# A change to a kernel

A Trainium2 kernel in raw Bass. Each change is traced through the code before it is run; then its result is given, and at the end why.

## The inputs

From the reference program:

~~~python
D_MODEL = 1024
BATCH = 1
SEQ = 512
DEPTH = 1
PLE_DIM = 256
EPS = 1e-6
GLA_HEADS = 4
GLA_DK = D_MODEL // 2 // GLA_HEADS
GLA_DV = D_MODEL // GLA_HEADS
GLA_RANK = 16
GLA_TAU = 16.0
GLA_CHUNK = 64
GLA_QK_W = GLA_HEADS * GLA_DK
GLA_V_W = GLA_HEADS * GLA_DV
ATT_GROUPS = ((128, 1), (512, 4), (2048, 16))
ATT_HEADS_PER_GROUP = 4
ATT_HEAD_DIM = 128
N_ATT_GROUPS = len(ATT_GROUPS)
N_ATT_HEADS = N_ATT_GROUPS * ATT_HEADS_PER_GROUP
ATT_W = ATT_HEADS_PER_GROUP * ATT_HEAD_DIM
ATT_BLOCK = 128
REL_BUCKETS = 32
REL_MAX_DIST = 2048
D_FF = 4 * D_MODEL
NEG_INF = -1e30
SPLIT_SIZES = (GLA_QK_W, GLA_QK_W, GLA_V_W, GLA_V_W, GLA_RANK,
               N_ATT_GROUPS * 3 * ATT_W, 2 * D_MODEL)
IN_COLS = sum(SPLIT_SIZES)
DEPTH_2 = 2
CHUNK = 64
A_HEADS = 4
A_WIDTH = D_MODEL
A_HEAD_DIM = A_WIDTH // A_HEADS
CONV_WIDTH = 4
B_HEADS = 8
B_WIDTH = D_MODEL
B_HEAD_DIM = B_WIDTH // B_HEADS
SB_BLOCK = 128
POOL_WINDOWS = (2, 4, 8, 16)
C_GROUPS = len(POOL_WINDOWS)
def setup_inputs(seed=0):
    out = dict(first_inputs(seed))
    for name, value in second_inputs(seed + 1).items():
        if name != "x":
            out[name + "_2"] = value
    return out
def setup_inputs(seed=0):
    import zlib
    import numpy as np
    out = dict(_drawn_inputs(seed))
    spreads = {}
    factors = {'ln1': 2.82,
     'b_a': 2.754,
     'gla_gn': 5.937,
     'ln3': 200.0,
     'post_norm_g_2': 2.889,
     'bias_i_2': 64.0,
     'head_norm_g_2': 4.201,
     'ln2': 7.067,
     'p': 3.075,
     'w_pp': 3.098,
     'w_pg': 4.45}
    for name, (base, spread) in spreads.items():
        noise = np.random.default_rng([zlib.crc32(name.encode()), seed]).standard_normal(out[name].shape)
        drawn = base * np.exp(spread * noise) if base else spread * noise
        out[name] = __import__('jax').numpy.asarray(drawn.astype(out[name].dtype))
    for name, factor in factors.items():
        out[name] = (out[name] * factor).astype(out[name].dtype)
    return out
~~~

## The kernel

This version passes the check below. Parts that the changes do not touch are left out, as marked.

~~~python
from contextlib import ExitStack
import numpy as np
import concourse.bass as bass
from concourse import mybir
F32 = mybir.dt.float32
F32R = mybir.dt.float32r
U32 = mybir.dt.uint32
ACT = mybir.ActivationFunctionType
ALU = mybir.AluOpType
AX = mybir.AxisListType.X
P = 128
SEQ = 512
MT = SEQ // P
D = 1024
KD = D // P
NCOL = 512
RING = 8
EPS = 1e-6
NEG = -1e30
GLA_HEADS, GLA_DK, GLA_DV, GLA_RANK, GLA_TAU, CHUNK = 4, 128, 256, 16, 16.0, 64
NCH = SEQ // CHUNK
ATT_HEADS, HD = 4, 128
ATT_GROUPS = ((128, 1), (512, 4), (2048, 16))
# ... lines 24 to 29 stand in the diff
C_WIDTH = 2 * D
DIAG = (3 * P - 1, 2 * P - 1, 2 * P - 1)
DIAG_AT = (0, DIAG[0], DIAG[0] + DIAG[1])
KEYS = (2 * P, P, P)
REPS = P // ATT_HEADS
def bucket_one_hot():
    out = np.zeros((REL_BUCKETS + 1, sum(DIAG)), np.float32)
    half = REL_BUCKETS // 2
    for g, (window, dil) in enumerate(ATT_GROUPS):
        for e in range(DIAG[g]):
            steps = (2 * P - 1 - e) if g == 0 else (P - 1 - e)
            ok = 0 <= steps <= P if g < 2 else steps >= 0 and steps % 4 == 0
            row = REL_BUCKETS
            if ok:
                dist = steps * (1 if g == 0 else 4)
                far = half + int(np.int32(
                    np.log(np.float32(max(dist, 1)) / half) / np.log(REL_MAX_DIST / half) * (REL_BUCKETS - half)))
                row = dist if dist < half else min(far, REL_BUCKETS - 1)
            out[row, DIAG_AT[g] + e] = 1.0
    return out
def pool_edges():
    t = np.arange(POOL_PAD) + 1
    return np.stack([w / np.minimum(t, w) for w in POOL_WINDOWS]).astype(np.float32)
class Slab:
    def __init__(self, name, sources, banks):
        self.name, self.sources, self.banks = name, sources, banks
        self.n = len(sources)
    def phys(self, c):
        return c % 4
def plan_slabs(W):
    slabs = []
    def slab(name, w, col, row=0, rows=D, banks=MT):
        slabs.append(Slab(name, [w[row + k * P:row + (k + 1) * P, col:col + NCOL] for k in range(rows // P)], banks))
# ... lines 63 to 77 left out
        for which in range(2):
# ... lines 79 to 91 left out
    def down(g):
        for i in range(2):
            slab("mlp_down", W["w_mlp2"], i * NCOL, row=g * NCOL, rows=NCOL)
# ... lines 95 to 104 left out
    at_b = at_if + 2 * LSTM_HEADS
    slabs.append(Slab("lstm_if", narrow(w_ab, at_if), 1))
    for at, name in enumerate(("lstm_q", "lstm_k", "lstm_v")):
        for i in range(2):
            slab(name, w_ab, at * D + i * NCOL)
    slabs.append(Slab("lstm_core", [], MT * LSTM_HEADS))
    for at, name in enumerate(("lstm_o", "lstm_z")):
# ... lines 112 to 114 left out
        for at, name in enumerate(("sb_q", "sb_k", "sb_v")):
# ... lines 116 to 119 left out
    for i in range(2):
        slab("even_out1", W["w_out_ab_2"], i * NCOL, row=D)
# ... lines 122 to 125 left out
    def pool_mix(g):
        slab("pool_mix", W["pool_w_2"], 0, row=g * NCOL, rows=NCOL)
# ... lines 128 to 134 left out
    for i in range(2):
        slab("odd_out1", W["w_out_c_2"], i * NCOL, row=D)
    first = bank0 = used0 = 0
    filled = [0] * 4
    for at, s in enumerate(slabs):
        s.at, s.first, s.bank0, s.used0, s.end = at, first, bank0, used0, bank0 + s.banks
# ... lines 141 to 149 left out
def two_blocks(nc, W, out):
    slabs = plan_slabs(W)
    by_name = {}
    for s in slabs:
        by_name.setdefault(s.name, []).append(s)
    blocks = [(s, j) for s in slabs for j in range(s.n)]
    n_blocks = len(blocks)
    ctx = ExitStack()
    with ctx:
        def sb(name, shape, dt=F32):
            return ctx.enter_context(nc.sbuf_tensor(name, shape, dt))
        def sem(name):
            return ctx.enter_context(nc.semaphore(name))
        w_raw = sb("w_raw", [P, RING, NCOL])
        w_hi = sb("w_hi", [P, RING, NCOL], F32R)
        w_lo = sb("w_lo", [P, RING, NCOL], F32R)
        act_hi = sb("act_hi", [P, KD, SEQ], F32R)
        act_lo = sb("act_lo", [P, KD, SEQ], F32R)
        aux0_at = nc.sbuf_base
        aux0_hi = sb("aux0_hi", [P, 4, SEQ], F32R)
        aux0_lo = sb("aux0_lo", [P, 4, SEQ], F32R)
        x = sb("x", [P, MT, D])
        ARENA = 22560
        arena_at = nc.sbuf_base
        arena = sb("arena", [P, ARENA])
        AUX1_AT = 18432
        ident = sb("ident", [P, P])
        chunk_ok = sb("chunk_ok", [P, P])
# ... lines 178 to 184 stand in the diff
        root = sb("root", [P, 16])
        rstd = sb("rstd", [P, 16])
        scale = sb("scale", [P, MT])
        att_negmax = sb("att_negmax", [P, 48])
        att_sum = sb("att_sum", [P, 48])
        att_tmp = sb("att_tmp", [P, 48])
        att_coef = sb("att_coef", [P, 48])
        decay = sb("decay", [P, 32])
        lstm_cols = sb("lstm_cols", [P, 48])
        lstm_den = sb("lstm_den", [P, 16])
        lstm_m = sb("lstm_m", [LSTM_HEADS, MT + 1])
        lstm_dec = sb("lstm_dec", [LSTM_HEADS, MT])
        lstm_b = sb("lstm_b", [LSTM_HEADS, 2])
        edges = sb("edges", [P, len(POOL_WINDOWS), POOL_PAD])
        proj = ctx.enter_context(nc.psum_tensor("proj", [P, 4, 512], F32))
        work = ctx.enter_context(nc.psum_tensor("work", [P, 4, 512], F32))
        def view(at, *shape):
            n = int(np.prod(shape))
            assert at + n <= ARENA, (at, shape)
            v = arena[:, at:at + n]
            names = "abc"[:len(shape)]
            if len(shape) == 1:
                return v
            return v.rearrange(f"p ({' '.join(names)}) -> p {' '.join(names)}", **{c: k for c, k in zip(names, shape)})
        aux1_hi = nc.alloc_sbuf_tensor_at("aux1_hi", [P, 4, SEQ], F32R, offset=arena_at + 4 * AUX1_AT)
        early = nc.alloc_sbuf_tensor_at("early", [P, 2 * 4 * SEQ], F32, offset=aux0_at)
        diag_rows = early[:, 0:sum(DIAG)]
        gla_silu = early[:].rearrange("p (m c) -> p m c", m=MT)
        aux1_lo = nc.alloc_sbuf_tensor_at("aux1_lo", [P, 4, SEQ], F32R, offset=arena_at + 4 * (AUX1_AT + 4 * SEQ))
        rows1, rows2 = view(0, P), view(P, P)
# ... lines 215 to 220 stand in the diff
        scaled_x = view(16384, MT, D - DIAG_TILES * P)
        scaled_x1 = view(18432, MT, D - DIAG_TILES * P)
        gla_o = view(0, MT, D)
        q_dec, k_in, k_out = view(4096, 4, SEQ), view(6144, 4, SEQ), view(8192, 4, SEQ)
        gla_b, k_tok = view(10240, 4, SEQ), view(10240, 4, SEQ)
        gla_v = view(12288, MT, D)
        gate_l1, gate_min = view(12288, 4, SEQ), view(14336, 4, SEQ)
        gla_state = view(16384, 2, GLA_HEADS, GLA_DV)
        reset, w_a2, gla_a = view(18432, SEQ), view(18944, SEQ), view(19456, SEQ)
        gla_att = view(18432, 4, SEQ)
        bias = [view(20480, 4, KEYS[0]), view(21504, 4, KEYS[1]), view(22016, 4, KEYS[2])]
        att_p = [view(4096, 4, 4 * KEYS[0]), view(8192, 4, 4 * KEYS[1]), view(10240, 4, 4 * KEYS[2])]
        att_q, att_k = view(12288, 4, SEQ), view(14336, 4, SEQ)
        att_v = [view(12288, MT, SEQ), view(14336, MT, SEQ), view(16384, MT, SEQ)]
        att_pt = [view(18432, 7 * P), view(19328, 4 * P), view(19840, 4 * P)]
        lse_rows, lse_max = view(18432, 3, SEQ), view(19968, SEQ)
        att_o = view(20480, 4, SEQ)
        mix = view(4096, 16, SEQ)
        relu, relu_sq = view(0, 2, SEQ), view(1024, 2, SEQ)
        ple_pp, ple_in, ple_sig = view(0, MT, D), view(4096, MT, PLE), view(5120, 2, SEQ)
        ln_f_row = view(8192, D)
        lstm_q, lstm_k = view(0, KD, SEQ), view(4096, KD, SEQ)
        conv_raw = view(8192, 4, SEQ)
        lstm_v, k_wa = view(8192, MT, LSTM_HEADS * (LSTM_HD + 1)), view(12304, MT, D)
        lstm_c = view(16400, 2 * LSTM_HEADS, LSTM_HD + 1)
# ... lines 246 to 252 stand in the diff
        sb_q, sb_k = [view(8192, 4, SEQ), view(4096, 4, SEQ)], [view(10240, 4, SEQ), view(6144, 4, SEQ)]
        sb_v, sb_o = [view(12288, MT, SEQ), view(14336, MT, SEQ)], view(0, MT, D)
        sb_l, sb_at = view(16384, 2, SEQ), view(17408, 2, SEQ)
        sb_gate = view(12288, MT, SEQ)
        y, y_gain = view(8192, MT, D), view(0, MT, D)
        post_row = [view(16384, D), view(17408, D)]
        odd_z = view(0, 16, SEQ)
        PADDED = POOL_PAD + SEQ
        pool_raw, pool_sum, pooled = view(8192, 4, PADDED), view(10304, 2, PADDED), view(12800, 4, SEQ)
        diag_dram = [nc.dram_tensor(f"bias_diag{g}", (4, P * DIAG[g]), F32, kind="Internal") for g in range(3)]
        LN1, LN2, LN3, PRE, GN, HN, BA, PS, CONV_AT = 0, 8, 16, 24, 40, 48, 56, 60, 76
        params_loaded, x_loaded = sem("params_loaded"), [sem(f"x_loaded{m}") for m in range(MT)]
        consts_ready = sem("consts_ready")
        raw_loaded = [sem(f"raw_loaded{j}") for j in range(RING)]
        hi_ready, lo_ready = sem("hi_ready"), sem("lo_ready")
        block_used = sem("block_used")
        proj_full, proj_free = sem("proj_full"), sem("proj_free")
        act_hi_ready, act_ready = sem("act_hi_ready"), sem("act_ready")
        aux_hi_ready, aux_ready = sem("aux_hi_ready"), sem("aux_ready")
        turned = sem("turned")
        vec_step, act_step, pool_step = sem("vec_step"), sem("act_step"), sem("pool_step")
        cols_full, cols_ready = sem("cols_full"), sem("cols_ready")
        rel_ready, diag_full, diag_copied = sem("rel_ready"), sem("diag_full"), sem("diag_copied")
        diag_spilled = [sem(f"diag_spilled{g}") for g in range(3)]
        bias_loaded = sem("bias_loaded")
        sums_ready, sums_added, root_ready = sem("sums_ready"), sem("sums_added"), sem("root_ready")
        sums2_ready, sums2_added, root2_ready = sem("sums2_ready"), sem("sums2_added"), sem("root2_ready")
        head_root_ready, scaled, x_scaled = sem("head_root_ready"), sem("scaled"), sem("x_scaled")
        x_gain_ready, scale_ready, y_added = sem("x_gain_ready"), sem("scale_ready"), sem("y_added")
        x_final, x_half = sem("x_final"), sem("x_half")
        gate_full, gate_l1_ready, gate_done = sem("gate_full"), sem("gate_l1_ready"), sem("gate_done")
        gla_exp, gla_rest = sem("gla_exp"), sem("gla_rest")
        ktok_full, ktok_ready = sem("ktok_full"), sem("ktok_ready")
        gla_att_full, gla_att_ready = sem("gla_att_full"), sem("gla_att_ready")
        gla_upd_full, gla_state_ready = sem("gla_upd_full"), sem("gla_state_ready")
        gla_o_full, gla_o_copied, gla_gated = sem("gla_o_full"), sem("gla_o_copied"), sem("gla_gated")
        logits_full, biased, max_ready, exp_ready = sem("logits_full"), sem("biased"), sem("max_ready"), sem("exp_ready")
        log_ready, lse_ready, lse_full = sem("log_ready"), sem("lse_ready"), sem("lse_full")
        lse_shifted, lse_exp, share_ready, share_full = sem("lse_shifted"), sem("lse_exp"), sem("share_ready"), sem("share_full")
        p_scaled, pt_full, pv_done, att_o_copied = sem("p_scaled"), sem("pt_full"), sem("pv_done"), sem("att_o_copied")
        pt_copied = [sem(f"pt_copied{g}") for g in range(3)]
        mix_ready = sem("mix_ready")
        squared = sem("squared")
        ple_loaded, ple_done = sem("ple_loaded"), sem("ple_done")
# ... lines 297 to 302 stand in the diff
        w_masked, w_ready, s_ready, q_inter = sem("w_masked"), sem("w_ready"), sem("s_ready"), sem("q_inter")
        lstm_kt_ready, lstm_upd_full, lstm_c_ready = sem("lstm_kt_ready"), sem("lstm_upd_full"), sem("lstm_c_ready")
        lstm_gated, ya_ready = sem("lstm_gated"), sem("ya_ready")
        sb_z_full, sb_abs, sb_l1, sb_t, sb_a = sem("sb_z_full"), sem("sb_abs"), sem("sb_l1"), sem("sb_t"), sem("sb_a")
        sb_at_full, sb_at_ready, sb_o_full, sb_o_copied = sem("sb_at_full"), sem("sb_at_ready"), sem("sb_o_full"), sem("sb_o_copied")
        yb_ready, post_loaded = sem("yb_ready"), sem("post_loaded")
        pool_done = sem("pool_done")
        stored = sem("stored")
        def counted(fills):
            at, out_ = 0, {}
            for name, n in fills:
                out_[name] = at
                at += n
            return out_
        ACT_AT = counted([("ln1", 8), ("gla", 8), ("mix", 8), ("ln2", 8), ("ln3", 8), ("pre0", 8), ("yb", 8),
                          ("pre1", 8), ("mixa", 8)])
        AUX_AT = counted([("att", 4), ("mlp", 4 * (D_FF // NCOL)), ("p", 2), ("ya", 8), ("pool", 16), ("mixb", 8)])
        TURN_AT = counted([("ln1", 8), ("gla", 8), ("ln2", 8), ("p", 2), ("ln3", 8), ("pre0", 8), ("ya", 8), ("yb", 8),
                           ("pre1", 8)])
        NORM = {name: n for n, name in enumerate(("ln1", "ln2", "ln3", "pre0", "pre1"))}
        SUMS_AT = counted([("ln1", 1), ("ln2", 1), ("ln3", 1), ("ln_f", 1), ("post0", MT), ("post1", MT)])
        ALL = slice(0, MT)
        def tile(m):
            return slice(m, m + 1)
        SUMS2_AT = {"pre0": 0, "pre1": 1}
        def end(name, which=-1):
            return by_name[name][which].end
# ... lines 330 to 347 left out
        heads_beside = spread(by_name["lstm_v"], LSTM_HEADS + 1)
# ... lines 349 to 403 left out
                                        c * NCOL:(c + 1) * NCOL]).then_inc(raw_loaded[b % RING], 16)
                                    b += 1
                    at += LOOP_TURNS * len(LOOP_SLABS)
                    continue
                for j, src in enumerate(s.sources):
                    load(s.first + j, src)
                at += 1
            for m in range(MT):
                sp.wait_ge(x_final, 2 * MT + m + 1)
                sp.dma_start(out[0, m * P:(m + 1) * P, :], x[:, m, :]).then_inc(stored, 16)
            sp.wait_ge(stored, 16 * MT)
        @block.gpsimd
        def _(pool):
            steps = [0]
            def step(ins):
                steps[0] += 1
                ins.then_inc(pool_step, 1)
                pool.wait_ge(pool_step, steps[0])
            step(pool.memset(ident[:], 0.0))
            step(pool.affine_select(out=ident[:], in_=ident[:], compare_op=ALU.not_equal, fill=1.0, base=0,
                                    pattern=[[-1, P]], channel_multiplier=1))
            for ok, fill, keep in ((chunk_ok, 1.0, 0.0), (upto_neg, 0.0, NEG)):
                step(pool.memset(ok[:], fill))
                step(pool.affine_select(out=ok[:], in_=ok[:], compare_op=ALU.is_ge, fill=keep, base=0,
                                        pattern=[[1, P]], channel_multiplier=-1))
            step(pool.memset(chunk_ok[0:CHUNK, CHUNK:P], 0.0))
            for ok, fill, keep in ((before_ok, 1.0, 0.0), (before_neg, 0.0, NEG)):
# ... lines 431 to 439 stand in the diff
            def rest(slot):
                return pool.tensor_tensor(w_lo[:, slot, :], w_raw[:, slot, :], w_hi[:, slot, :].bitcast(F32), ALU.subtract)
            with pool.Fori(0, n_blocks // RING) as turn:
                for slot in range(RING):
                    pool.wait_ge(hi_ready, turn * RING + (slot + 1))
                    rest(slot).then_inc(lo_ready, 1)
            for b in range(n_blocks - n_blocks % RING, n_blocks):
                pool.wait_ge(hi_ready, b + 1)
                rest(b % RING).then_inc(lo_ready, 1)
        @block.scalar
        def _(act):
            steps = [0]
            def step(ins):
                steps[0] += 1
                ins.then_inc(act_step, 1)
                act.wait_ge(act_step, steps[0])
            def w_hi_of(b):
                act.wait_ge(raw_loaded[b % RING], 16 * (b // RING + 1))
                if b >= RING:
                    wait_used(act, b - RING)
                act.copy(w_hi[:, b % RING, :], w_raw[:, b % RING, :]).then_inc(hi_ready, 1)
            prepared = [0]
            def prepare(end_):
                while prepared[0] < end_:
                    w_hi_of(prepared[0])
                    prepared[0] += 1
            def ahead(s):
# ... lines 467 to 474 left out
            def fill_hi(pair, base, n, turn=None, gain=None, src=None, ready=None, after=0, k0=0):
# ... lines 476 to 478 left out
                for k in range(k0, n):
                    hi, _ = tile(k)
                    if turn is not None:
                        act.wait_ge(turned, turn + k + 1)
                        if gain is None:
                            act.copy(hi, work[:, k % 4, :]).then_inc(sem_, 1)
# ... lines 485 to 487 left out
                    else:
                        act.wait_ge(ready[0], ready[1](k))
                        act.copy(hi, src[:, k, :]).then_inc(sem_, 1)
# ... lines 491 to 557 left out
            for g in range(3):
                act.wait_ge(diag_copied, g + 1)
                act.dma_start(diag_dram[g].ap().rearrange("h (r j e) -> (h r) j e", r=REPS, j=ATT_HEADS),
                              diag_rows[:, DIAG_AT[g]:DIAG_AT[g] + DIAG[g]].unsqueeze(1).to_broadcast([P, ATT_HEADS, DIAG[g]]))\
                   .then_inc(diag_spilled[g], 16)
            ahead(by_name["gla_k"][0])
            for i, s in enumerate(by_name["gla_v"]):
                ahead(s)
                for m in range(MT):
                    act.copy(gla_v[:, m, i * NCOL:(i + 1) * NCOL], bank(s, m)).then_inc(proj_free, 1)
# ... lines 568 to 571 left out
            for h in range(GLA_HEADS):
                act.wait_ge(ktok_full, h + 1)
                act.copy(k_tok[:, h, :], work[:, h, :]).then_inc(ktok_ready, 1)
            act.preload_act_table_set("silu_and_others")
            def output_copied(m):
                for b in range(2):
                    act.wait_ge(gla_o_full, 2 * m + b + 1)
                    act.copy(gla_o[:, m, b * 512:(b + 1) * 512], work[:, b, :]).then_inc(gla_o_copied, 1)
# ... lines 580 to 592 left out
            for g in range(3):
# ... lines 594 to 596 left out
                for h in range(ATT_HEADS):
# ... lines 598 to 602 left out
                    act.copy(dst, src).then_inc(proj_free, 1)
# ... lines 604 to 613 left out
            def values(g):
                s = by_name[f"att_v{g}"][0]
                ahead(s)
                for m in range(MT):
                    act.copy(att_v[g][:, m, :], bank(s, m)).then_inc(proj_free, 1)
# ... lines 619 to 623 left out
            for h in range(ATT_HEADS):
# ... lines 625 to 627 left out
                act.copy(att_pt[0][:, 0:512], work[:, 0, :]).then_inc(pt_copied[0], 1)
                act.copy(att_pt[0][:, 512:7 * P], work[:, 1, 0:3 * P]).then_inc(pt_copied[0], 1)
# ... lines 630 to 666 left out
            with act.Fori(0, LOOP_TURNS) as i:
                b = s0.first
                def loop_hi(n):
                    nonlocal b
                    for _ in range(n):
# ... lines 672 to 683 left out
                        act.copy(w_hi[:, b % RING, :], w_raw[:, b % RING, :]).then_inc(hi_ready, 1)
# ... lines 685 to 700 left out
            for i, s in enumerate(by_name["ple_p"]):
                ahead(s)
                for m in range(MT):
                    act.copy(ple_pp[:, m, i * NCOL:(i + 1) * NCOL], bank(s, m)).then_inc(proj_free, 1)
# ... lines 705 to 718 left out
                embedding_gate(first, m, m)
            prepare(second.first + second.n)
            for m in range(MT):
                both_squared(m, 0)
            for m in range(MT):
                if m == MT - 1:
                    prepare(second.first + second.n + 2)
                embedding_gate(second, m, MT + m)
                if m == MT - 1:
                    sqrt_table()
                ins = both_squared(m, 1)
            ins.then_inc(sums_ready, 1)
            act.wait_ge(scale_ready, 1)
            second_root(scale[:], 0, MT, eps=eps_sq_col)
            token_root("ln_f")
            prepare(second.first + second.n + 5)
            fill_hi("act", ACT_AT["pre0"], KD, turn=TURN_AT["pre0"], gain=PRE, after=end("ple_gate"))
            ahead(by_name["lstm_if"][0])
            act.preload_act_table_set("natural_log_exp_and_others")
            act.wait_ge(lstm_if_copied, 1)
            act.dma_start(row["f"], if_rows[LSTM_HEADS:]).then_inc(lstm_f_moved, 16)
            act.wait_ge(lstm_f_ready, 1)
            step(act.activation(row["l1"], row["f"], ACT.Abs))
            step(act.activation(row["l1"], row["l1"], ACT.Exp, scale=-1.0))
            act.activation(row["l1"], row["l1"], ACT.Ln, bias=1.0).then_inc(lstm_l1, 1)
            act.wait_ge(lstm_rows, 1)
            act.activation(row["inter"], row["inter"], ACT.Exp).then_inc(lstm_exps, 1)
# ... lines 746 to 751 stand in the diff
                    act.wait_ge(conv_done, 4 * n + c + 1)
                    t = (lstm_q, lstm_k)[n // 2][:, 4 * (n % 2) + c, :]
                    act.activation(t, t, ACT.Silu).then_inc(conv_silu, 1)
            for n, s in enumerate(conv_slabs):
                ahead(s)
                for c in range(4):
                    if n:
                        act.wait_ge(conv_done, 4 * (n - 1) + c + 1)
                    act.copy(conv_raw[:, c, :], bank(s, c)).then_inc(proj_free, 1)
                if n:
                    convolved(n - 1)
            for s, j in heads_beside[0] + heads_beside[1]:
                prepare(s.first + j + 1)
            convolved(3)
            v4 = lstm_v.rearrange("p m (h c) -> p m h c", h=LSTM_HEADS)
            for h in range(LSTM_HEADS):
                if h + 1 < LSTM_HEADS:
                    for s, j in heads_beside[h + 2]:
                        prepare(s.first + j + 1)
                else:
                    ahead(by_name["lstm_v"][1])
                act.wait_ge(w_masked, h + 1)
                for m in range(MT):
                    w_ = lstm_w[:, h % 2, m * P:(m + 1) * P]
                    ins = act.activation(w_, w_, ACT.Exp, bias=lstm_cols[:, m * 4 + h:m * 4 + h + 1])
                ins.then_inc(w_ready, 1)
                for s, j in heads_beside[h + 1]:
                    if j == s.n - 1:
                        i = by_name["lstm_v"].index(s)
                        for m in range(MT):
                            act.copy(v4[:, m, 2 * i:2 * i + 2, 0:LSTM_HD],
# ... lines 783 to 793 left out
            head_roots(lambda r: lstm_h[:, r // LSTM_HEADS, (r % LSTM_HEADS) * LSTM_HD:(r % LSTM_HEADS + 1) * LSTM_HD])
# ... lines 795 to 821 left out
            def weights_copied(u):
# ... lines 823 to 826 left out
                act.copy(sb_at[:, u % 2, 0:nk], work[:, 2, 0:nk]).then_inc(sb_at_ready, 1)
            def values_copied(half):
                s = by_name["sb_v"][half]
                for m in range(MT):
                    act.copy(sb_v[half][:, m, :], bank(s, m)).then_inc(proj_free, 1)
# ... lines 832 to 883 left out
            def pool_hi_of(n):
                act.wait_ge(pool_done, n + 1)
                act.copy(aux(n % 8)[0], pooled[:, n % 4, :]).then_inc(aux_hi_ready, 1)
            for g, s in enumerate(by_name["pool_in"]):
                ahead(s)
                for c in range(4):
                    if g:
                        act.wait_ge(pool_done, 4 * (g - 1) + c + 1)
                    act.copy(pool_raw[:, c, POOL_PAD:PADDED], bank(s, c)).then_inc(proj_free, 1)
# ... lines 893 to 908 left out
        def _(vec):
            steps = [0]
            def step(ins):
                steps[0] += 1
                ins.then_inc(vec_step, 1)
                vec.wait_ge(vec_step, steps[0])
# ... lines 915 to 917 left out
            def fill_lo(pair, base, n, turn=False, gain=None, src=None, k0=0):
                hi_sem, sem_ = (act_hi_ready, act_ready) if pair == "act" else (aux_hi_ready, aux_ready)
                for k in range(k0, n):
                    hi, lo = tile_of(pair)(k)
                    vec.wait_ge(hi_sem, base + k + 1)
                    v = work[:, k % 4, :] if turn else src[:, k, :]
                    if gain is None:
                        vec.tensor_tensor(lo, v, hi.bitcast(F32), ALU.subtract).then_inc(sem_, 1)
                    else:
                        vec.scalar_tensor_tensor(lo, v, cols[:, gain + k:gain + k + 1], hi.bitcast(F32),
                                                 ALU.mult, ALU.subtract).then_inc(sem_, 1)
# ... lines 929 to 963 left out
            vec.tensor_copy(rel_rep[0:REL_BUCKETS + 1, :].rearrange("b (c r) -> b c r", r=REPS),
                            rel_rows[0:REL_BUCKETS + 1, :].unsqueeze(2).to_broadcast([REL_BUCKETS + 1, 3 * ATT_HEADS, REPS]))\
# ... lines 966 to 979 left out
            step(vec.tensor_tensor(gate_min, gate_min, gate_l1, ALU.subtract))
# ... lines 981 to 985 left out
            vec.tensor_tensor(gate_l1.rearrange("p h (c t) -> p (h c) t", t=CHUNK),
                              b_chunks[:, :, CHUNK - 1:CHUNK].to_broadcast([P, GLA_HEADS * NCH, CHUNK]),
                              b_chunks, ALU.subtract).then_inc(gla_rest, 1)
# ... lines 989 to 1005 left out
            for h in range(GLA_HEADS):
                vec.wait_ge(gla_att_full, h + 1)
                vec.copy_predicated(gla_att[:, h, :].rearrange("p (m t) -> p m t", m=MT),
                                    chunk_ok[:].bitcast(U32).unsqueeze(1).to_broadcast([P, MT, P]),
# ... lines 1010 to 1035 left out
            for g in range(3):
# ... lines 1037 to 1045 left out
                for h in range(ATT_HEADS):
# ... lines 1047 to 1051 left out
                    if g == 0:
# ... lines 1053 to 1055 left out
                        ins = biased_logits(p_[:, 2:4, :], work[:, b0 + 1, :].rearrange("p (z k) -> p z k", z=2),
                                            b_.unsqueeze(1).to_broadcast([P, 2, 2 * P]))
                    else:
                        ins = biased_logits(p_, work[:, h, :].rearrange("p (z k) -> p z k", z=4),
                                            b_.unsqueeze(1).to_broadcast([P, 4, P]))
# ... lines 1061 to 1066 left out
            vec.tensor_tensor(att_tmp[:], att_tmp[:], att_negmax[:], ALU.subtract).then_inc(lse_ready, 1)
# ... lines 1068 to 1076 left out
            vec.tensor_tensor(lse_rows[0:4], lse_rows[0:4], top_.unsqueeze(1).to_broadcast([4, 3, SEQ]), ALU.subtract)\
# ... lines 1078 to 1082 left out
            vec.tensor_tensor(lse_rows[0:4], lse_rows[0:4], top_.unsqueeze(1).to_broadcast([4, 3, SEQ]), ALU.mult)\
# ... lines 1084 to 1126 left out
            def mlp_rest(full, n, par, n0):
                for c in range(4):
# ... lines 1129 to 1135 left out
                    vec.tensor_tensor(lo, relu_sq[:, c % 2, :], hi.bitcast(F32), ALU.subtract).then_inc(aux_ready, 1)
# ... lines 1137 to 1178 left out
            fill_lo("act", ACT_AT["pre0"], 3, turn=True, gain=PRE)
            vec.wait_ge(root_ready, at)
            step(vec.reciprocal(rstd[:, ALL], root[:, ALL]))
            for m in range(MT):
                fill_lo("act", ACT_AT["pre0"], 4 + m, turn=True, gain=PRE, k0=3 + m)
                vec.tensor_scalar(x[:, m, :], ple_pp[:, m, :], rstd[:, m:m + 1], None, ALU.mult).then_inc(x_final, 1)
            fill_lo("act", ACT_AT["pre0"], KD, turn=True, gain=PRE, k0=3 + MT)
            H = LSTM_HEADS
            vec.tensor_copy(if_rows, bank(by_name["lstm_if"][0], 0)[0:2 * H, :]).then_inc(lstm_if_copied, 1)
            vec.wait_ge(lstm_if_copied, 1)
            vec.tensor_scalar(row["i"], if_rows[0:H], lstm_b[:, 0:1], None, ALU.add).then_inc(proj_free, 1)
            vec.wait_ge(lstm_f_moved, 16)
            vec.tensor_scalar(row["f"], row["f"], lstm_b[:, 1:2], None, ALU.add).then_inc(lstm_f_ready, 1)
            vec.wait_ge(lstm_f_ready, 1)
            step(vec.tensor_scalar(row["min"], row["f"], 0.0, None, ALU.min))
            step(vec.memset(lstm_reset, 1.0))
            step(vec.memset(lstm_reset.rearrange("p (m t) -> p m t", m=MT)[:, :, 0:1], 0.0))
            step(vec.memset(lstm_m[:, 0:1], 0.0))
            vec.wait_ge(lstm_l1, 1)
            step(vec.tensor_tensor(row["min"], row["min"], row["l1"], ALU.subtract))
            step(vec.tensor_tensor_scan(row["b"], lstm_reset[0:H, :], row["min"], 0.0, ALU.mult, ALU.add))
            step(vec.tensor_tensor(row["a"], row["i"], row["b"], ALU.subtract))
            for c in range(MT):
                t0, t1 = c * P, (c + 1) * P
                step(vec.tensor_tensor_scan(row["e"][:, t0:t1], row["a"][:, t0:t1], row["a"][:, t0:t1],
                                            lstm_m[:, c:c + 1], ALU.max, ALU.max))
                step(vec.tensor_tensor(lstm_m[:, c + 1:c + 2], row["b"][:, t1 - 1:t1], row["e"][:, t1 - 1:t1], ALU.add))
# ... lines 1206 to 1218 stand in the diff
                    vec.tensor_copy(decay[:, 0:MT * H], work[:, 1, 0:MT * H]).then_inc(lstm_cols_ready, 1)
                    vec.wait_ge(lstm_cols_ready, 2)
                for i, s in enumerate(by_name[name]):
                    for c in range(4):
                        u, o_ = conv_raw[:, c, :], dst[:, 4 * i + c, :]
                        vec.wait_ge(proj_free, s.bank0 + c + 1)
                        tap = [cols[:, CONV_AT + k * 16 + 8 * at + 4 * i + c:CONV_AT + k * 16 + 8 * at + 4 * i + c + 1]
                               for k in range(CONV)]
                        step(vec.tensor_scalar(o_, u, tap[CONV - 1], None, ALU.mult))
                        for back in range(1, CONV):
                            ins = vec.scalar_tensor_tensor(o_[:, back:], u[:, 0:SEQ - back], tap[CONV - 1 - back], o_[:, back:],
                                                           ALU.mult, ALU.add)
                            if back < CONV - 1:
                                step(ins)
                        ins.then_inc(conv_done, 1)
            va = lstm_v.rearrange("p m (h c) -> p m h c", h=H)
            vec.wait_ge(conv_done, 16)
            step(vec.memset(va[:, :, :, LSTM_HD:LSTM_HD + 1], 1.0))
            for h in range(H):
                vec.wait_ge(neg_e_full, h + 1)
                vec.tensor_tensor(lstm_w[:, h % 2, :].rearrange("p (m t) -> p m t", m=MT),
                                  work[:, 1, :].rearrange("p (m t) -> p m t", m=MT),
                                  upto_neg[:].unsqueeze(1).to_broadcast([P, MT, P]), ALU.add).then_inc(w_masked, 1)
                vec.wait_ge(qk_full, h + 1)
                vec.wait_ge(inter_full, h + 1)
                for kk in range(2):
                    q_ = lstm_q[:, 2 * h + kk, :]
# ... lines 1246 to 1260 left out
            for m in range(MT):
                for h in range(H):
                    vec.wait_ge(proj_full, core.bank0 + 4 * m + h + 1)
                    den = lstm_den[:, m * 4 + h:m * 4 + h + 1]
# ... lines 1265 to 1308 left out
            def terms(u):
# ... lines 1310 to 1315 left out
                ones = one_col[:, 0:1].to_broadcast([P, nk])
                step(vec.tensor_tensor_scan(l_[:, ::-1], ones, l_[:, ::-1], 0.0, ALU.mult, ALU.add))
                step(vec.tensor_tensor(l_, z, l_, ALU.subtract))
# ... lines 1319 to 1393 left out
            def pool_lo_of(n):
                vec.wait_ge(aux_hi_ready, AUX_AT["pool"] + n + 1)
                hi, lo = aux(n % 8)
                vec.tensor_tensor(lo, pooled[:, n % 4, :], hi.bitcast(F32), ALU.subtract).then_inc(aux_ready, 1)
# ... lines 1398 to 1403 left out
            for g, s in enumerate(by_name["pool_in"]):
# ... lines 1405 to 1407 left out
                for c in range(4):
# ... lines 1409 to 1419 left out
                    vec.scalar_tensor_tensor(pooled[:, n % 4, :], src[:, POOL_PAD:], 1.0 / w, raw[:, POOL_PAD:],
                                             ALU.mult, ALU.subtract).then_inc(pool_done, 1)
# ... lines 1422 to 1428 left out
        def _(pe):
# ... lines 1430 to 1508 left out
            def turn_tile(src, k, ready_sem, base, k_src=None, by_root=False, tiles=range(MT)):
                if k >= 4:
                    pe.wait_ge(ready_sem, base + k - 3)
# ... lines 1512 to 1523 left out
            def turn(src, ready_sem, base):
                return ahead_of(lambda k: turn_tile(src, k, ready_sem, base))
# ... lines 1526 to 1711 left out
            down_pair(0)
            with pe.Fori(0, LOOP_TURNS) as i:
                for at, s in enumerate(LOOP_SLABS):
                    t = at // 3
                    for j in range(s.n):
                        pe.wait_ge(lo_ready, i * LOOP_BLOCKS + (s.first + j + 1))
                        if at % 3:
                            pe.wait_ge(aux_ready, i * 8 + (AUX_AT["mlp"] + 4 * (1 + t) + j + 1))
                        slab_block(s, j, "tokens" if at % 3 else "features", f"aux{(1 + t) % 2}" if at % 3 else "act", j,
                                   natural, lambda c: pe.wait_ge(proj_free, i * LOOP_BANKS + s.need[c]))
            pe.wait_ge(ple_loaded, 32)
            for k in range(PLE // P):
                turn_tile(ple_in, k, aux_ready, AUX_AT["p"])
            down_pair(D_FF // NCOL - 1)
            for s in by_name["ple_p"]:
                slab(s, "tokens", pair="aux0", ready=(aux_ready, AUX_AT["p"]))
            pe.wait_ge(aux_ready, AUX_AT["p"] + 2)
            slab(by_name["ple_gate"][0], "tokens", ready=ready_act("ln3"), before=turn_norm("ln3"))
            slab_by_bank(by_name["ple_gate"][1], "act")
            narrow_slab(by_name["lstm_if"][0], 0, ready=ready_act("pre0"), before=turn_norm("pre0", ple_pp))
            H = LSTM_HEADS
            for s in by_name["lstm_q"]:
                slab(s, "features")
            pe.wait_ge(lstm_exps, 4)
            pe.wait_ge(act_ready, ACT_AT["pre0"] + KD)
            for at, r in enumerate(("a", "wa", "emt")):
                for m in range(MT):
# ... lines 1739 to 1745 stand in the diff
                for s, j in todo:
                    pe.wait_ge(lo_ready, s.first + j + 1)
# ... lines 1748 to 1753 stand in the diff
                    pe.wait_ge(s_ready, h)
                for m in range(MT):
                    for kk in range(2):
                        ins = pe.matmul(work[:, 0, natural(m)], lstm_k[:, 2 * h + kk, natural(m)], lstm_q[:, 2 * h + kk, natural(m)],
                                        start=(kk == 0), stop=(kk == 1))
# ... lines 1759 to 1768 stand in the diff
                    for mm in range(2):
                        for kk in range(2):
                            at = mm * LSTM_HD + kk * P
                            ins = pe.transpose(work[:, 3, at:at + P], lstm_k[:, 2 * h + kk, natural(2 * pair + mm)], ident[:])
                    ins.then_inc(lstm_kt_full, 1)
                    todo = heads_beside[h + 1]
                    blocks_beside(todo[:2] if pair == 0 else todo[2:], "tokens")
            core = by_name["lstm_core"][0]
            va = lstm_v.rearrange("p m (h c) -> p m h c", h=H)
            pe.wait_ge(proj_free, end("lstm_v"))
            pe.wait_ge(s_ready, H)
            pe.wait_ge(lstm_kt_ready, 2 * H)
            for m in range(MT):
                for h in range(H):
                    if m:
                        pe.wait_ge(proj_free, core.need[4 * m + h])
                    ins = pe.matmul(proj[:, h, 0:LSTM_HD + 1], lstm_s[:, h, natural(m)], va[:, m, h, :], start=True, stop=(m == 0),
                                    skip_group_check=True)
                    if m == 0:
                        ins.then_inc(proj_full, 1)
                for h in range(H):
                    if m:
                        pe.wait_ge(lstm_c_ready, 8 * (m - 1) + 2 * h + 2)
                        for kk in range(2):
                            ins = pe.matmul(proj[:, h, 0:LSTM_HD + 1], lstm_q[:, 2 * h + kk, natural(m)], lstm_c[:, 2 * h + kk, :],
                                            start=False, stop=(kk == 1), skip_group_check=True)
                        ins.then_inc(proj_full, 1)
# ... lines 1796 to 1889 left out
~~~

## The check

Each version is built for the chip and then run in the instruction-level simulator with its race detector on. The run must end, and the outputs must be finite and agree with the reference within bounds. A version can fail by a data race, a semaphore race, a deadlock, NaN or inf, wrong values, a read of memory that it has not written, or a refusal by the build. The simulator fills memory that was never written with NaN and refuses most reads of bytes that still belong to an earlier tile. The race detector takes semaphore waits and drains, with what follows from them, as order. Queue order serves between TensorE's matmuls and transposes, except in the row-tile case below; on another engine it does not order a compute instruction's write after an earlier compute instruction's read, whatever the distance. It also counts as data races, when nothing orders them, two engines on one PSUM bank and 32-partition quadrant, reads included; two matmuls from different row tiles of one tiling mode into one bank and quadrant; and two Pool instructions in which different Q7 cores both read or both write the same 16 partitions, the cores being counted from each operand's start partition. A wait on an engine's compute instruction covers its earlier compute instructions. Most reads of SBUF or PSUM bytes last written under another tensor's name are refused, padding included.

## Change 1, to the kernel above

~~~diff
--- before.py
+++ after.py
@@ -24,6 +24,7 @@
 REL_BUCKETS, REL_MAX_DIST = 32, 2048
 D_FF, PLE = 4 * D, 256
 LSTM_HEADS, LSTM_HD, CONV = 4, 256, 4
+LO_AT = 32
 SB_HEADS = 8
 POOL_WINDOWS = (2, 4, 8, 16)
 POOL_PAD = 16
@@ -178,7 +179,7 @@
         upto_neg = sb("upto_neg", [P, P])
         before_ok = sb("before_ok", [P, P])
         before_neg = sb("before_neg", [P, P])
-        sel = sb("sel", [LSTM_HEADS, LSTM_HEADS, P])
+        sel = sb("sel", [LO_AT + LSTM_HEADS, LSTM_HEADS, P], F32R)
         cols = sb("cols", [P, 140])
         eps_col, eps_sq_col, one_col = sb("eps_col", [P, 1]), sb("eps_sq_col", [P, 1]), sb("one_col", [P, 1])
         stat = sb("stat", [P, 16])
@@ -215,6 +216,7 @@
         rel_rows = view(2 * P, 12)
         rel_rep = view(3 * P, 3 * P)
         one_hot = view(2048, sum(DIAG))
+        sel_made = view(16384, LSTM_HEADS, P)
         squares = view(12288, 16, NCOL)
         DIAG_TILES = 3
         root_diag = view(12288, MT, P)
@@ -246,7 +248,10 @@
         lstm_s, lstm_w = view(18456, 4, SEQ), view(20504, 2, SEQ)
         row = {k: view(16400 + i * SEQ, SEQ)[0:LSTM_HEADS, :] for i, k in enumerate(
             ("i", "f", "min", "l1", "b", "a", "e", "wa", "emt"))}
-        row["neg_e"], row["inter"] = view(21528, SEQ)[0:LSTM_HEADS, :], view(22040, SEQ)[0:LSTM_HEADS, :]
+        row["neg_e"], row["inter"] = row["l1"], row["min"]
+        LO_END = LO_AT + LSTM_HEADS
+        parts = {name: nc.alloc_sbuf_tensor_at(f"parts_{name}", [LO_END, SEQ], F32R, offset=arena_at + 4 * at)
+                 for name, at in (("neg_e", 21528), ("inter", 22040))}
         if_rows = view(16400 + 8 * SEQ, SEQ)[0:2 * LSTM_HEADS, :]
         lstm_reset = view(21008, SEQ)
         lstm_h, gate_tmp = view(4096, MT, D), view(17408, 2, SEQ)
@@ -297,6 +302,7 @@
         lstm_if_copied, lstm_f_moved = sem("lstm_if_copied"), sem("lstm_f_moved")
         lstm_f_ready, lstm_l1 = sem("lstm_f_ready"), sem("lstm_l1")
         lstm_rows, lstm_exps = sem("lstm_rows"), sem("lstm_exps")
+        inter_hi, parts_ready = sem("inter_hi"), sem("parts_ready")
         lstm_cols_full, lstm_cols_ready = sem("lstm_cols_full"), sem("lstm_cols_ready")
         conv_done, conv_silu = sem("conv_done"), sem("conv_silu")
         qk_full, neg_e_full, inter_full, lstm_kt_full = sem("qk_full"), sem("neg_e_full"), sem("inter_full"), sem("lstm_kt_full")
@@ -431,9 +437,12 @@
                 step(pool.memset(ok[:], fill))
                 step(pool.affine_select(out=ok[:], in_=ok[:], compare_op=ALU.is_gt, fill=keep, base=0,
                                         pattern=[[-1, P]], channel_multiplier=1))
-            step(pool.memset(sel[:], 0.0))
-            step(pool.affine_select(out=sel[:], in_=sel[:], compare_op=ALU.not_equal, fill=1.0, base=0,
-                                    pattern=[[-1, LSTM_HEADS], [0, P]], channel_multiplier=1))
+            sel_ = sel_made[0:LO_AT + LSTM_HEADS]
+            step(pool.memset(sel_, 0.0))
+            for at in (0, LO_AT):
+                step(pool.affine_select(out=sel_[at:at + LSTM_HEADS], in_=sel_[at:at + LSTM_HEADS], compare_op=ALU.not_equal,
+                                        fill=1.0, base=0, pattern=[[-1, LSTM_HEADS], [0, P]], channel_multiplier=1))
+            step(pool.tensor_copy(sel[:], sel_))
             step(pool.memset(one_col[:], 1.0))
             pool.memset(eps_sq_col[:], EPS * EPS)
             pool.memset(eps_col[:], EPS).then_inc(consts_ready, 1)
@@ -746,6 +755,8 @@
             act.activation(row["wa"], row["wa"], ACT.Exp).then_inc(lstm_exps, 1)
             act.activation(row["emt"], row["emt"], ACT.Exp, scale=-1.0).then_inc(lstm_exps, 1)
             act.activation(lstm_dec[:], lstm_dec[:], ACT.Exp).then_inc(lstm_exps, 1)
+            act.wait_ge(lstm_exps, 4)
+            act.copy(parts["inter"][0:LSTM_HEADS, :], row["inter"]).then_inc(inter_hi, 1)
             conv_slabs = by_name["lstm_q"] + by_name["lstm_k"]
             def convolved(n):
                 for c in range(4):
@@ -1206,13 +1217,23 @@
             def chunks(r):
                 return row[r].rearrange("p (m t) -> p m t", m=MT)
             e_last = chunks("e")[:, :, P - 1:P]
-            vec.tensor_scalar(row["neg_e"], row["e"], -1.0, None, ALU.mult)
+            step(vec.memset(lstm_den[:, 0:1], 0.0))
+            zeros = lstm_den[0:LO_END, 0:1].to_broadcast([LO_END, SEQ])
+            step(vec.tensor_copy(parts["neg_e"][:], zeros))
+            step(vec.tensor_copy(parts["inter"][:], zeros))
+            step(vec.tensor_scalar(row["neg_e"], row["e"], -1.0, None, ALU.mult))
+            step(vec.tensor_copy(parts["neg_e"][0:H, :], row["neg_e"]))
+            vec.tensor_tensor(parts["neg_e"][LO_AT:LO_END, :], row["neg_e"], parts["neg_e"][0:H, :].bitcast(F32), ALU.subtract)\
+               .then_inc(parts_ready, 1)
             vec.tensor_tensor(chunks("inter"), lstm_m[:, 0:MT].unsqueeze(2).to_broadcast([H, MT, P]), chunks("e"), ALU.subtract)
             vec.tensor_tensor(chunks("wa"), chunks("a"), e_last.to_broadcast([H, MT, P]), ALU.subtract)
             vec.tensor_tensor(row["emt"], row["b"], row["e"], ALU.add)
             vec.tensor_tensor(lstm_dec[:], lstm_m[:, 0:MT], e_last[:, :, 0], ALU.subtract).then_inc(lstm_rows, 1)
             for at, (dst, name) in enumerate(((lstm_q, "lstm_q"), (lstm_k, "lstm_k"))):
                 if at:
+                    vec.wait_ge(inter_hi, 1)
+                    vec.tensor_tensor(parts["inter"][LO_AT:LO_END, :], row["inter"], parts["inter"][0:H, :].bitcast(F32), ALU.subtract)\
+                       .then_inc(parts_ready, 1)
                     vec.wait_ge(lstm_cols_full, 1)
                     vec.tensor_copy(lstm_cols[:], work[:, 0, 0:48]).then_inc(lstm_cols_ready, 1)
                     vec.wait_ge(lstm_cols_full, 2)
@@ -1739,7 +1760,7 @@
                     ins = pe.transpose(work[:, 0, 16 * at + 4 * m:16 * at + 4 * m + 4], row[r][:, natural(m)], ident[0:H, 0:H])
             ins.then_inc(lstm_cols_full, 1)
             for h in range(H):
-                ins = pe.matmul(work[:, 1, h * MT:(h + 1) * MT], sel[:, h, :], lstm_dec[:], start=True, stop=True)
+                ins = pe.matmul(work[:, 1, h * MT:(h + 1) * MT], sel[0:H, h, :].bitcast(F32), lstm_dec[:], start=True, stop=True)
             ins.then_inc(lstm_cols_full, 1)
             slabs_of("lstm_k", "features")
             def blocks_beside(todo, kind):
@@ -1748,6 +1769,7 @@
                     slab_block(s, j, kind, "act", j, natural, lambda c: pe.wait_ge(proj_free, s.need[c]))
             blocks_beside(heads_beside[0], "tokens")
             pe.wait_ge(lstm_cols_ready, 2)
+            pe.wait_ge(parts_ready, 2)
             for h in range(H):
                 pe.wait_ge(conv_silu, 8 + 2 * h + 2)
                 if h:
@@ -1759,10 +1781,10 @@
                 ins.then_inc(qk_full, 1)
                 if h:
                     pe.wait_ge(w_masked, h)
-                pe.matmul(work[:, 1, :], sel[:, h, :], row["neg_e"], start=True, stop=True).then_inc(neg_e_full, 1)
+                pe.matmul(work[:, 1, :], sel[:, h, :], parts["neg_e"][:], start=True, stop=True).then_inc(neg_e_full, 1)
                 if h:
                     pe.wait_ge(q_inter, h)
-                pe.matmul(work[:, 2, :], sel[:, h, :], row["inter"], start=True, stop=True).then_inc(inter_full, 1)
+                pe.matmul(work[:, 2, :], sel[:, h, :], parts["inter"][:], start=True, stop=True).then_inc(inter_full, 1)
                 for pair in range(2):
                     if h or pair:
                         pe.wait_ge(lstm_kt_ready, 2 * h + pair)
~~~

### Trace

1. The diff, hunk by hunk.
- `LO_AT = 32`: a constant.
- `sel` goes from [4, 4, 128] F32 to [36, 4, 128] F32R, 2048 bytes per partition in both.
- `sel_made = view(16384, 4, 128)`: arena floats 16384..16896.
- `row["neg_e"]`, `row["inter"]` become aliases of `row["l1"]`, `row["min"]`. Two new tensors `parts_neg_e`, `parts_inter`, each [36, 512] F32R, stand at floats 21528 and 22040.
- Semaphores `inter_hi`, `parts_ready`.
- Pool: builds `sel_made`, then copies it into `sel`.
- ACT: copies the high part of `inter`.
- Vector: zero fills, high and low parts of `neg_e`, and later the low part of `inter`.
- TensorE: the `lstm_dec` matmul reads `sel[0:H]` as F32; one new wait; two broadcast matmuls with K = 36 in F32R, into work banks 1 and 2.

2. Addresses. `row` starts at 16400: i 16400, f 16912, min 17424, l1 17936, b 18448, a 18960, e 19472, wa 19984, emt 20496..21008. `lstm_reset` is 21008..21520. `lstm_w` is 20504..21528, and `lstm_s` is 18456..20504. `parts` takes 21528..22040 and 22040..22552, below ARENA = 22560. The two parts do not overlap each other or `lstm_w`. Byte offsets 86112 and 88160 are multiples of 32. Allocation does not grow.

3. Pool block. Do different Q7 cores collide on one partition? `memset(sel_)` starts at partition 0, while the second `affine_select` starts at 32, so core 0 may handle partitions that core 2 filled. Each sits in `step`, which waits `pool_step` on that instruction, and `tensor_copy(sel[:], sel_)` is stepped too. The Trainium skill (GPSIMD Engine Reference) asks for a completion wait exactly there, and it is present.

4. Contents of `sel`. The memset covers 36 partitions. The select on [0:4] puts 1.0 where partition equals head. The select on [32:36] does the same if the channel number counts from the operand's start, since `base=0` in both trips. If it counted absolute partitions, rows 32..35 would stay zero and the low part would be lost. The Trainium skill does not say which. Core counting by operand start is consistent with the relative reading; this stays a small risk. Rows 4..31 are zero and written, so no NaN enters K = 36.

5. Does another early writer use 16384..16896? `squares = view(12288, 16, NCOL)` spans to 20480, and `scaled_x` begins at 16384. The ln1 code is left out. A sum over x [P, 4, 1024] needs eight 512-wide slots, 12288..16384, which would stop just short. A scaled x needs a root, whose bias column `eps_col` comes after these pool steps through `consts_ready`. The printed lines show no racing writer; the slot choice for ln1 is not printed. `one_hot` ends at 2941 and `rel_rep` at 768, so neither meets it.

6. Aliasing on `l1`. ACT writes it by Abs, Exp, Ln and increments `lstm_l1`. Vector waits `lstm_l1` >= 1 and reads it in a stepped subtract. `step(vec.tensor_scalar(row["neg_e"], ...))` writes it later. Both the reads and the earlier write are ordered.

7. Aliasing on `min`. Its last reader is the stepped `tensor_tensor_scan(row["b"], ...)`. The new writer `chunks("inter")` follows on Vector after several waits. ACT's Exp waits `lstm_rows`, whose increment is later on Vector than the `inter` write. TensorE's transposes read only `a`, `wa`, `emt`. Closed.

8. Vector zero fills. `lstm_den[:, 0:1]` is memset on 128 partitions and stepped, then read as [36, 512] by broadcast. Both `parts` tensors are written whole under their own names. The high part of `neg_e` goes to partitions 0..3, stepped. The low part reads `row["neg_e"]` and the high part, both from partition 0, and writes partitions 32..35. Two SBUF inputs share a quadrant, so the hang condition of the Trainium skill's VectorE page does not arise, and the output starts on a quadrant boundary. No later Vector instruction before the heads writes those inputs: `inter` is `min`, another range.

9. The widened writes, 36 partitions instead of 4: who used 21528..22552 last? `aux1_lo` is 20480..22528, read by TensorE in the last `down_pair`. TensorE later issues `lstm_if`, and Vector reads that bank before this code; TensorE matmuls complete in program order. The old readers are done.

10. `inter` parts. ACT: `wait_ge(lstm_exps, 4)`, met by its four increments (inter, wa, emt, dec), then the copy into partitions 0..3. The zero fill was stepped before `lstm_rows`, which ACT waited on earlier, so zeros cannot overwrite the copy. Vector at `at = 1`: `wait_ge(inter_hi, 1)`, then the subtract. That wait covers the Exp, since a wait on an engine's compute instruction covers its earlier compute instructions. Closed.

11. `parts_ready` and deadlock. Vector increments to 1 before `lstm_rows`, and to 2 at the start of `at = 1`. TensorE waits for 2 after `lstm_cols_ready` 2, which Vector posts after the second increment. Vector reaches `at = 1` after `lstm_q` convolution, which needs only `lstm_q` banks and ACT copies. ACT posts `inter_hi` before those copies. Nothing in this chain waits on the head loop. Each new semaphore has one incrementing engine. The value 2 implies that ACT's high part landed as well, through `inter_hi`.

12. Overwrites after the reads. `lstm_c` is 16400..18456 and covers `min` and `l1`. Its update needs TensorE's later products, after TensorE waited `parts_ready` 2, so the subtract's reads are finished. In the head loop, h = 0, 1, 2 and 3 all read `parts` only, and no writer returns there before `ya` fills aux1. Those fills follow the heads' results and write `aux1_lo` under its own name before it is read.

13. Matmuls. `sel[:, h, :]` is [36, 128] F32R, and the moving side is [36, 512] F32R. The output is 512 fp32, one bank. Both operands were written by instructions with F32R outputs: pool copy, vector copies and subtracts, ACT copy. Both start at partition 0, so these two matmuls are on one row tile. `w_masked` and `q_inter` still guard banks 1 and 2. The `lstm_dec` matmul takes K = 4 on both sides, F32 against F32, and 0/1 survive rounding.

14. Values. Column h gives 1·hi[h] + 1·lo[h], with zeros elsewhere. `hi` is rounded and `lo` is the fp32 remainder rounded again, the same split as weights and activations. exp of `inter` is at most 1, because the max scan starts at `lstm_m`. Large `bias_i_2` rows keep their residue in `lo`, so the exponent argument stays accurate.

15. Weighing. No printed fault is met. The riskiest new access is pool's scratch at 16384 early on, with the select at partition 32 beside it; the latter closes by `step`, the former rests on the `consts_ready` order in lines partly left out. The head-loop reads of `parts` close by `pe.wait_ge(parts_ready, 2)`. The forecast is a pass, with a data race at the scratch as the main alternative.

Verdict before the run: it passes the check (chance of passing: 78 in 100).

### Result

The version passed the check. It also gave the right result on a Trainium2 chip.

## Why change 1 passed

A near version was refused by the build:

~~~text
AssertionError: memset: ap has dtype dt.float32r, which MEMSET cannot write (the compiler back end fails NEFF generation with NCC_IXCG864, an ISA check); memset a float32 bitcast of the access pattern instead, ap.bitcast(dt.float32), which fills it with the constant's float32 bits (a float32r matmul truncates the low 12 mantissa bits of whatever the tile holds)
  line 1904, in kernel: two_blocks(nc, aps, out)
  line 419, in two_blocks: @block.gpsimd
  line 439, in _: step(pool.memset(sel_, 0.0))
~~~

From that version to this one (the hunks that bear on the fault; one other is left out):

~~~diff
--- before.py
+++ after.py
@@ -217,4 +217,5 @@
         rel_rep = view(3 * P, 3 * P)
         one_hot = view(2048, sum(DIAG))
+        sel_made = view(16384, LSTM_HEADS, P)
         squares = view(12288, 16, NCOL)
         DIAG_TILES = 3
@@ -250,5 +251,6 @@
         row["neg_e"], row["inter"] = row["l1"], row["min"]
         LO_END = LO_AT + LSTM_HEADS
-        parts = {"neg_e": view(21528, SEQ)[0:LO_END, :].bitcast(F32R), "inter": view(22040, SEQ)[0:LO_END, :].bitcast(F32R)}
+        parts = {name: nc.alloc_sbuf_tensor_at(f"parts_{name}", [LO_END, SEQ], F32R, offset=arena_at + 4 * at)
+                 for name, at in (("neg_e", 21528), ("inter", 22040))}
         if_rows = view(16400 + 8 * SEQ, SEQ)[0:2 * LSTM_HEADS, :]
         lstm_reset = view(21008, SEQ)
@@ -436,9 +438,10 @@
                 step(pool.affine_select(out=ok[:], in_=ok[:], compare_op=ALU.is_gt, fill=keep, base=0,
                                         pattern=[[-1, P]], channel_multiplier=1))
-            sel_ = sel[:]
+            sel_ = sel_made[0:LO_AT + LSTM_HEADS]
             step(pool.memset(sel_, 0.0))
             for at in (0, LO_AT):
                 step(pool.affine_select(out=sel_[at:at + LSTM_HEADS], in_=sel_[at:at + LSTM_HEADS], compare_op=ALU.not_equal,
                                         fill=1.0, base=0, pattern=[[-1, LSTM_HEADS], [0, P]], channel_multiplier=1))
+            step(pool.tensor_copy(sel[:], sel_))
             step(pool.memset(one_col[:], 1.0))
             pool.memset(eps_sq_col[:], EPS * EPS)
@@ -1215,6 +1218,8 @@
                 return row[r].rearrange("p (m t) -> p m t", m=MT)
             e_last = chunks("e")[:, :, P - 1:P]
-            step(vec.memset(parts["neg_e"], 0.0))
-            step(vec.memset(parts["inter"], 0.0))
+            step(vec.memset(lstm_den[:, 0:1], 0.0))
+            zeros = lstm_den[0:LO_END, 0:1].to_broadcast([LO_END, SEQ])
+            step(vec.tensor_copy(parts["neg_e"][:], zeros))
+            step(vec.tensor_copy(parts["inter"][:], zeros))
             step(vec.tensor_scalar(row["neg_e"], row["e"], -1.0, None, ALU.mult))
             step(vec.tensor_copy(parts["neg_e"][0:H, :], row["neg_e"]))
~~~

`sel` is now F32R, yet it still has to be filled by memset and select. The passing code never memsets an F32R access pattern. `sel_made = view(16384, LSTM_HEADS, P)` is an F32 view of `arena`, and `step(pool.memset(sel_, 0.0))` and both selects work on it. `step(pool.tensor_copy(sel[:], sel_))` then writes the F32R tensor.

The near version had `sel_ = sel[:]`, and the build stopped at `step(pool.memset(sel_, 0.0))` with "ap has dtype dt.float32r, which MEMSET cannot write". That rule comes from the message. The near version's `vec.memset(parts["neg_e"], 0.0)` and `vec.memset(parts["inter"], 0.0)` likely break the same rule, though the build never reached them (not run). This version memsets the F32 column `lstm_den[:, 0:1]` and copies its broadcast into each `parts` tensor.

The order also holds. The pool steps wait on `pool_step`, which matters because a select starting at partition 32 puts those rows on core 0, while the memset had them on core 2. Both `parts` tensors are zeroed over all 36 partitions under their own names before the high and low rows are written. `pe.wait_ge(parts_ready, 2)` stands before the matmuls that read them.

The trace in hindsight. The forecast was right. Steps 8, 10, 11 and 13 carry it: full zero fill, `inter_hi`, `parts_ready` at 2, and F32R outputs for both matmul operands. The trace never asked whether memset may write F32R, so it missed what `sel_made` and `zeros` are for; step 13 came nearest.

Step 5 rested on left-out ln1 lines; the pass shows that the checker met no race at 16384..16896. Step 4 left open how the select at partition 32 counts channels; the correct values make the relative count likely, since otherwise rows 32 to 35 would stay zero. Steps 9 and 12 leaned on unprinted `down_pair` and `ya` lines.

To carry over. When a tile becomes float32r, check every instruction that initialises it: the build refuses a memset of it, so memset a float32 bitcast of it, or fill a float32 tile and copy it over, with a completion wait or an explicit drain between pool steps that touch the same bytes.
